# A change to a kernel

A Trainium2 kernel in Tile. Each change is traced through the code before it is run; then its result is given, and at the end why.

## The inputs

From the reference program:

~~~python
D_MODEL = 1024
BATCH = 1
SEQ = 1024
DEPTH = 1
N_NSA_HEADS = 8
NSA_KV_GROUPS = 2
NSA_HEAD_DIM = 64
CMP_LEN = 32
CMP_STRIDE = 16
CMP_HIDDEN = 256
SLC_BLOCK = 64
SLC_TOP_N = 16
WINDOW = 512
N_MLA_HEADS = 8
MLA_NOPE_DIM = 64
MLA_ROPE_DIM = 32
MLA_V_DIM = 64
MLA_Q_LORA = 256
MLA_KV_LORA = 128
ROPE_THETA = 10000.0
MIX_WIDTH = N_NSA_HEADS * NSA_HEAD_DIM + N_MLA_HEADS * MLA_V_DIM
D_FF = -(-8 * D_MODEL // (3 * 256)) * 256
D_PLE = 256
QBLK = 128
ALPHA = (2 * DEPTH) ** 0.25
BETA = (8 * DEPTH) ** -0.25
LN_EPS = 1e-5
RMS_EPS = 1e-6
NEG_INF = -1e30
FORCE_SCORE = 1e6
NSA_KV_W = NSA_KV_GROUPS * NSA_HEAD_DIM
IN_SPLITS = (N_NSA_HEADS * NSA_HEAD_DIM, NSA_KV_W, NSA_KV_W, NSA_KV_W, NSA_KV_W, NSA_KV_W, NSA_KV_W,
             3 * N_NSA_HEADS, MLA_Q_LORA, MLA_KV_LORA, MLA_ROPE_DIM)
D_IN = sum(IN_SPLITS)
kernel_name = 'hybrid_nsa_mla_deepnorm_block'
_first_inputs = setup_inputs
_narrow_inputs = setup_inputs
~~~

The reference program's inputs, by name, type and shape:

~~~text
x: float32 [1, 1024, 1024]
p: float32 [1, 1, 1024, 256]
w_in: float32 [1, 1024, 1720]
w_ck1: float32 [1, 2048, 256]
w_ck2: float32 [1, 256, 64]
pos_ck: float32 [1, 32, 64]
w_cv1: float32 [1, 2048, 256]
w_cv2: float32 [1, 256, 64]
pos_cv: float32 [1, 32, 64]
mla_q_norm: float32 [1, 256]
w_uq: float32 [1, 256, 768]
mla_kv_norm: float32 [1, 128]
w_ukv: float32 [1, 128, 1024]
w_out: float32 [1, 1024, 1024]
ln1_g: float32 [1, 1024]
ln1_b: float32 [1, 1024]
w_up: float32 [1, 1024, 5632]
w_down: float32 [1, 2816, 1024]
ln2_g: float32 [1, 1024]
ln2_b: float32 [1, 1024]
w_ple_gate: float32 [1, 1024, 1024]
w_ple: float32 [1, 256, 1024]
ln3_g: float32 [1, 1024]
ln3_b: float32 [1, 1024]
~~~

## The kernel

This version passes the check below. Parts that the changes do not touch are left out, as marked.

~~~python
import math
import numpy as np
import concourse.bass as bass
import concourse.tile as tile
from concourse import mybir
F32 = mybir.dt.float32
F32R = mybir.dt.float32r
AF = mybir.ActivationFunctionType
OP = mybir.AluOpType
PSUM = bass.MemoryType.PSUM
T = 1024
D = 1024
KT = D // 128
NB = T // 128
DH = 64
NCMP = 63
CSTEP = 16
HID = 256
WIN = 512
FF = 2816
NF = FF // 128
QL = 256
HM = 8
QKD = 96
ALPHA = 2.0 ** 0.25
LN_EPS = 1e-5
RMS_EPS = 1e-6
BIG = 1e33
LOWEST = 1e30
GELU_C = math.sqrt(2.0 / math.pi)
SLOTS = 43
HALVES = 12
DPAIRS = 11
SKEW = 6
PVLAG = 2
CDMA = 1
LATK = (1, 1)
LATQ = (2, 5)
LATV = ((-4, 18), (-1, 20), (-1, 20), (2, 22), (4, 24), (5, 26), (7, 27), (9, 28))
BATCH = ((0, 1), (1, 2), (2, 3), (3, 4))
LATW = (53, 64, 64, 104)
LATA = (67, 4, 1, 3, 4, 7)
LATZ = (109, 113, 117, 118, 121, 122, 125)
QORD = (tuple(range(8)), tuple(range(8))[::-1])
CORD = 12
CAHEAD = 2
OUTW = (3, 7, 9, 11, 13)
OUTD = 1
OUTE = ("pp", "ad", "ap", "pp", "ap", "pp", "pp", "pp")
LAG = 2
SLOT = T
def f(ap):
    return ap.bitcast(F32)
def build(tc, A, out, dbg=None, stop=None):
    with tc.tile_pool(name="sb", bufs=1) as sb, tc.tile_pool(name="dr", bufs=1, space=bass.MemoryType.DRAM) as dr:
        with tc.manual_schedule():
            body(tc, sb, dr, A, out, dbg, stop)
def body(tc, sb, dr, A, out, dbg, stop):
    nc = tc.nc
    pe, act, dve, pool = nc.tensor, nc.scalar, nc.vector, nc.gpsimd
    def dump(name, ap):
        if dbg is not None and name in dbg:
            nc.sync.dma_start(dbg[name], f(ap) if ap.dtype == F32R else ap)
    def slot(dt=F32, n=SLOT):
        return sb.tile([128, SLOT], dt, name="b", tag="b", bufs=SLOTS)[:, :n]
    def kslot(n, dt=F32R):
        return sb.tile([128, 64 + T], dt, name="kk", tag="kk", bufs=4)[:, :n]
    def hslot(dt=F32, n=512):
        return sb.tile([128, 512], dt, name="h", tag="h", bufs=HALVES)[:, :n]
    def small(shape, tag, bufs, dt=F32):
        return sb.tile(shape, dt, name=tag, tag=tag, bufs=bufs)
    psum = {}
    def banks_of(n):
        if psum:
            psum["pool"].release()
            psum.clear()
        if n:
            psum["pool"] = tc.alloc_tile_pool(name="ps", bufs=1, space=PSUM, reuse_waits="tile")
            psum["n"] = n
    def bank():
        return psum["pool"].tile([128, 512], F32, name="p", tag="p", bufs=psum["n"])
    banks_of(8)
    def hi(h, x, eng):
        if eng == "a":
            act.activation(h, x, AF.Copy)
        else:
            pool.tensor_scalar(h, x, 1.0, 1.0, op0=OP.mult, op1=OP.mult)
    def lo(h, l, x, eng):
        if eng == "d":
            dve.tensor_sub(l, x, f(h))
        else:
            pool.tensor_tensor(l, x, f(h), op=OP.subtract)
    def hi_lo(h, l, x, eng="ad"):
        hi(h, x, eng[0])
        lo(h, l, x, eng[1])
    def mm3(ps, ah, al, bh, bl, start, stop, more=False):
        pe.matmul(ps, ah, bh, start=start, stop=False, skip_group_check=more)
        pe.matmul(ps, ah, bl, start=False, stop=False, skip_group_check=more)
        pe.matmul(ps, al, bh, start=False, stop=stop, skip_group_check=more)
    def load_small(name, shape):
        t = sb.tile(shape, F32, name=name)
        nc.sync.dma_start(t, A[name])
        return t
    items = []
    for k in range(0, KT, 2):
        items += [(("x", k), A["xT"][k], T, "ad"),
                  (("B", k), A["wB"][:, k:k + 2, :].rearrange("p k n -> p (k n)"), 768, "pd"),
                  (("x", k + 1), A["xT"][k + 1], T, "ad")]
    for k in range(0, KT, 2):
        items.append((("A", k), A["wA"][:, k:k + 2, :].rearrange("p k n -> p (k n)"), 624, "pd"))
    def proj_item(ct):
        items.append((("T", ct), A["wT"][ct].rearrange("p k n -> p (k n)"), 1024, "pd"))
    for ct in (6, 7):
        proj_item(ct)
    proj_item(0)
    for nm, ct in (("k", 1), ("v", 4)):
        for j in range(0, CSTEP, 4):
            if j == CORD:
                proj_item(ct)
            items.append(((nm, j), A[f"wc{nm}1"][:, j:j + 4, :].rearrange("p j n -> p (j n)"), 1024, "pd"))
    proj_item(5)
    items.append((("w", 2), A["wc2"], 512, "pd"))
    for ct in (2, 3):
        proj_item(ct)
    for k in range(2):
        items.append((("uq", k), A["wuq"][:, k, :], 768, "pd"))
    items.append((("ukv", 0), A["wukv"], 1024, "pd"))
    for k in range(KT):
        items.append((("out", k), A["wout"][k], D, OUTE[k]))
    for k in range(2):
        items.append((("p", k), A["pT"][k], T, "pd"))
        items.append((("ple", k), A["wple"][k], D, "pd"))
    for k in range(KT):
        items.append((("gate", k), A["wgate"][k], D, "pd"))
    where = {it[0]: i for i, it in enumerate(items)}
    assert len(where) == len(items)
    raw, parts = {}, {}
    at = {"dma": 0, "split": 0, "limit": where[("uq", 0)]}
    def room(dt=F32, n=512):
        return hslot(dt, n) if n <= 512 else slot(dt, n)
    def fetch(to):
        while at["dma"] < min(to, at["limit"]):
            key, src, n, eng = items[at["dma"]]
            raw[key] = room(n=n)
            step = n if key[0] != "x" else 512
            for c in range(0, n, step):
                nc.sync.dma_start(raw[key][:, c:c + step], src[:, c:c + step])
            at["dma"] += 1
    def split(to):
        fetch(to)
        while at["split"] < min(to, at["limit"]):
            key, src, n, eng = items[at["split"]]
            r = raw.pop(key)
            h, l = room(F32R, n), room(F32R, n)
            step = n if key[0] != "x" else 512
            for c in range(0, n, step):
                hi_lo(h[:, c:c + step], l[:, c:c + step], r[:, c:c + step], eng)
            parts[key] = (h, l)
            at["split"] += 1
    def split_apart(key):
        def first():
            k, src, n, eng = items[at["split"]]
            assert k == key
            at["limit"] = max(at["limit"], at["split"] + 1)
            fetch(at["split"] + 1)
            parts[key] = room(F32R, n), room(F32R, n)
            hi(parts[key][0], raw[key], eng[0])
            at["split"] += 1
        def second():
            h, l = parts[key]
            lo(h, l, raw.pop(key), items[where[key]][3][1])
        return first, second
    def get(key, ahead=1, dma=3):
        i = where[key] + 1
        split(i + ahead)
        fetch(i + dma)
        return parts.pop(key)
# ... lines 178 to 187 left out
    ident = sb.tile([128, 128], F32, name="ident")
    half = sb.tile([128, 1], F32, name="half")
    gate = sb.tile([128, NB, 24], F32, name="gate")
    kpe = sb.tile([128, NB, 32], F32, name="kpe")
    rstd = sb.tile([128, 2, NB, 2], F32, name="rstd")
    dve.memset(half, -0.5)
    X = {}
# ... lines 195 to 210 left out
    def evac_b(tb, ps):
        t = lat[tb // 2][:, tb % 2, :]
        if tb % 2:
            act.activation(t, ps[:, :384], AF.Copy)
        else:
            dve.tensor_copy(t, ps[:, :384])
    natural("B", 384, evac_b, True)
    nc.sync.dma_start(ident, A["ident"])
    cs = load_small("cs", [128, NB, 64])
    def rms():
        for tb in range(NB):
            sq = hslot(n=QL)
            t = lat[tb // 2][:, tb % 2, :]
            act.activation(sq, t[:, :QL], AF.Square, scale=1.0 / 16.0, accum_out=rstd[:, 0, tb, 0:1])
            act.activation(sq[:, :128], t[:, QL:], AF.Square, accum_out=rstd[:, 0, tb, 1:2])
        dve.tensor_scalar(rstd[:, 0, :, 0], rstd[:, 0, :, 0], 1.0, RMS_EPS, op0=OP.mult, op1=OP.add)
        dve.tensor_scalar(rstd[:, 0, :, 1], rstd[:, 0, :, 1], 1.0 / 128, RMS_EPS, op0=OP.mult, op1=OP.add)
        pool.tensor_tensor(rstd[:, 1, :, :], rstd[:, 0, :, :],
                           half.rearrange("p (a b) -> p a b", a=1).to_broadcast([128, NB, 2]), op=OP.pow)
    VV = [[slot(F32R, T).rearrange("p (t b a d) -> p t b a d", t=4, b=2, a=2) for _ in range(2)] for g in range(2)]
    kg = hslot().rearrange("p (t n) -> p t n", t=NB)
    def evac_a(tb, ps):
        v = ps[:, :256].rearrange("p (b g d) -> p b g d", b=2, g=2)
        V = [VV[g][tb // 4][:, tb % 4] for g in range(2)]
        for g in range(2):
            act.activation(V[g][:, :, 0, :], v[:, :, g, :], AF.Copy)
        act.activation(kg[:, tb, :56], ps[:, 256:312], AF.Copy)
        for g in range(2):
            dve.tensor_sub(V[g][:, :, 1, :], v[:, :, g, :], f(V[g][:, :, 0, :]))
    rms()
    natural("A", 312, evac_a, False)
    def gates_rope():
        act.activation(gate, kg[:, :, 32:56], AF.Exp, scale=-1.0)
        t = hslot().rearrange("p (a t d) -> p a t d", a=2, t=NB)
        dve.tensor_mul(t[:, 0, :, :], kg[:, :, :32], cs[:, :, :32])
        dve.tensor_mul(t[:, 1, :, :16], kg[:, :, 16:32], cs[:, :, 32:48])
        dve.tensor_mul(t[:, 1, :, 16:], kg[:, :, :16], cs[:, :, 48:])
        dve.tensor_add(kpe, t[:, 0, :, :], t[:, 1, :, :])
        dve.tensor_scalar(gate, gate, 1.0, None, op0=OP.add)
        dve.reciprocal(gate, gate)
    gates_rope()
    QS = [None] * 8
    KS = [[None, None], [None, None]]
    KW = [[None, None], [None, None]]
    KC2 = [None, None]
    def evac_q(ct, t0, ps):
        ts = slice(t0, t0 + ps.shape[1])
        rows = [(slice(64 * o, 64 * o + 64), slice(64 - 64 * o, 128 - 64 * o)) for o in (0, 1)]
        sc = [-0.125 * 2.0 ** (2 * ct + o + 1) for o in (0, 1)]
        if t0 == 0:
            QS[2 * ct:2 * ct + 2] = [slot(F32R, T), slot(F32R, T)]
        Q = QS[2 * ct:2 * ct + 2]
        for q, (r, r2), s in zip(Q, rows, sc):
            act.activation(q[r, ts], ps[r, :], AF.Copy, scale=s)
        for q, (r, r2), s in zip(Q, rows, sc):
            dve.scalar_tensor_tensor(q[r2, ts], ps[r, :], s, f(q[r, ts]), op0=OP.mult, op1=OP.subtract)
    def evac_k(K, off):
        def go(ct, t0, ps):
            ts = slice(off + t0, off + t0 + 512)
            if t0 == 0:
                for g in (0, 1):
                    K[g] = [kslot(off + T) if off else slot(F32R, T) for _ in range(2)]
            rows = [(slice(64 * g, 64 * g + 64), slice(64 - 64 * g, 128 - 64 * g)) for g in (0, 1)]
            for i in (0, 1):
                for (h, l), r in zip(K, rows):
                    act.activation(h[r[i], ts], ps[r[0], :], AF.Copy)
            for i in (0, 1):
                for (h, l), r in zip(K, rows):
                    dve.tensor_sub(l[r[i], ts], ps[r[0], :], f(h[r[0], ts]))
        return go
    def evac_c(i):
        def go(ct, t0, ps):
            if t0 == 0:
                KC2[i] = slot(n=T).rearrange("p (g u) -> p g u", g=2)
            us = slice(t0 // 2, t0 // 2 + 256)
            for g in (0, 1):
                src = ps[64 * g:64 * g + 64, :].rearrange("p (u two) -> p two u", two=2)
                for par in (0, 1):
                    dst = KC2[i][64 * par:64 * par + 64, g, us]
                    if par:
                        dve.tensor_copy(dst, src[:, par, :])
                    else:
                        act.activation(dst, src[:, par, :], AF.Copy)
        return go
    def proj_t(ct, evac, between=None, n=512):
        wh, wl = get(("T", ct), 0)
# ... lines 297 to 309 left out
    VC = sb.tile([128, 2, 2, DH], F32R, name="VC")
    blks = {}
    def comp_blk(i, j0):
        js = slice(j0, j0 + 4)
        blk, bh, bl = hslot(n=4 * N2), hslot(F32R, 4 * N2), hslot(F32R, 4 * N2)
        b4 = blk.rearrange("p (j g c) -> p j g c", j=4, g=2)
        for g in range(2):
# ... lines 317 to 319 left out
            dve.tensor_tensor(b4[:, :, g, :], src,
                              cpos[i][:, js].rearrange("p (j o) -> p j o", o=1).to_broadcast([128, 4, NCMP]),
                              op=OP.add)
        hi_lo(bh, bl, blk, "ad")
        blks[i, j0] = bh, bl
    phs = [None, None]
    csteps = [(i, j0) for i in range(2) for j0 in range(0, CSTEP, 4)]
    def comp_prep(n):
        if n < len(csteps):
            i, j0 = csteps[n]
            comp_blk(i, j0)
            split(where["kv"[i], j0] + 1)
    def comp_mm(i):
        def go(q):
            if q == 0:
                phs[i] = bank()
            j0 = 4 * q
            wh, wl = get(("kv"[i], j0), 0, CDMA)
            bh, bl = blks.pop((i, j0))
            for j in range(4):
                bs = slice(j * N2, j * N2 + N2)
                ws = slice(j * HID, j * HID + HID)
                mm3(phs[i][:N2, :HID], bh[:, bs], bl[:, bs], wh[:, ws], wl[:, ws],
                    j0 + j == 0, j0 + j == CSTEP - 1)
            comp_prep(4 * i + q + CAHEAD)
        return go
    def comp_act(ph):
        u = slot(n=4 * HID).rearrange("p (a n) -> p a n", a=4)[:N2]
        p = ph[:N2, :HID]
        act.activation(u[:, 0, :], p, AF.Square)
        dve.tensor_scalar(u[:, 1, :], u[:, 0, :], 0.044715 * GELU_C, GELU_C, op0=OP.mult, op1=OP.add)
        dve.tensor_mul(u[:, 2, :], p, u[:, 1, :])
        act.activation(u[:, 3, :], u[:, 2, :], AF.Tanh)
        dve.tensor_scalar(u[:, 3, :], u[:, 3, :], 0.5, 0.5, op0=OP.mult, op1=OP.add)
        dve.tensor_mul(u[:, 0, :], u[:, 3, :], p)
        return u[:, 0, :]
    def comp_tr(u):
        hh, hl = hslot(F32R, 256), hslot(F32R, 256)
        pt = bank()
        for m in range(2):
            pe.transpose(pt[:, m * 128:m * 128 + N2], u[:, m * 128:m * 128 + 128], ident[:N2, :N2])
        src = pt[:, :256].rearrange("p (m c) -> p m c", m=2)[:, :, :N2].rearrange("p m (g c) -> p m g c", g=2)
        for z in (hh, hl):
            dve.memset(f(z).rearrange("p (n c) -> p n c", c=64)[:, :, 63:], 0.0)
        h4, l4 = [z.rearrange("p (m g c) -> p m g c", m=2, g=2) for z in (hh, hl)]
        for m in range(2):
            act.activation(h4[:, m, :, :NCMP], src[:, m], AF.Copy)
            dve.tensor_sub(l4[:, m, :, :NCMP], src[:, m], f(h4[:, m, :, :NCMP]))
        return hh, hl
    def ahead(key):
        return lambda q: split(where[key] + 1) if q == 0 else None
# ... lines 371 to 383 left out
    for g in range(2):
        act.activation(KS[g][0][:, :64], pk[:, g * 64:g * 64 + 64], AF.Copy)
        dve.tensor_sub(KS[g][1][:, :64], pk[:, g * 64:g * 64 + 64], f(KS[g][0][:, :64]))
    (hh, hl), (w2h, w2l) = hv, (w2h[:, 256:], w2l[:, 256:])
# ... lines 388 to 393 left out
    for g in range(2):
        src = pv[:64, g * 64:g * 64 + 64]
        for r in (slice(0, 64), slice(64, 128)):
            act.activation(VC[r, g, 0, :], src, AF.Copy)
            dve.tensor_sub(VC[r, g, 1, :], src, f(VC[:64, g, 0, :]))
    proj_t(2, evac_q, ahead(("T", 3)))
# ... lines 400 to 407 left out
    MX = {}
    def mix_tile(part, tb):
        if (part, tb // 2) not in MX:
            MX[part, tb // 2] = slot(n=T).rearrange("p (t k q) -> p t k q", t=2, k=4)
        return MX[part, tb // 2][:, tb % 2]
    def fused(W, ps, bias, scale, m):
        dve.tensor_tensor_reduce(out=W, in0=ps, in1=bias, op0=OP.add, op1=OP.min, scale=scale, scalar=LOWEST,
                                 accum_out=m)
    def qk_mm(ps, terms, c0, c1):
        for i, (q, k) in enumerate(terms):
            pe.matmul(ps, q, k[:, c0:c1], start=i == 0, stop=i == len(terms) - 1)
    def scores(W, n, terms, head, bias, scale, st, hbias=None, WH=None):
        S = psum["pool"].tile([128, 2, 512], F32, name="s", tag="s", bufs=2)
# ... lines 421 to 433 left out
        if head:
            fused(WH, ph, hbias, scale, st[:, 0:1])
        m = st[:, 1:2] if head else st[:, 0:1]
        if nch == 1:
            fused(W[:, :n], S[:, 0, off:off + w], bias, scale, m)
        else:
            fused(W[:, :n].rearrange("p (c w) -> p c w", c=2), S[:, :, off:off + w],
                  bias.rearrange("p (c w) -> p c w", c=2), scale, m)
    class Unit:
        def __init__(self, n, head, gates, guard, qk):
            self.n, self.head, self.gates, self.guard, self._qk = n, head, gates, guard, qk
            self.k = 2 if head else 1
        def qk(self, G, i):
            k = self.k
            if G.st is None:
                G.st = small([128, 24], "st", 4)
            self.low, self.sum, self.inv = [G.st[:, (4 * z + i) * k:(4 * z + i + 1) * k] for z in range(3)]
            self.W = slot(n=self.n)
            self.WH = small([128, 64], "wh", 12) if self.head else None
            self.rows = [self.WH, self.W] if self.head else [self.W]
            self._qk(self)
        def ex(self):
            for m, w in enumerate(self.rows):
                act.activation(w, w, AF.Exp, bias=self.low[:, m:m + 1], scale=-1.0,
                               accum_out=self.sum[:, m:m + 1])
        def scale(self):
            for m, w in enumerate(self.rows):
                pool.tensor_scalar(w, w, self.inv[:, m:m + 1],
                                   self.gates[m], op0=OP.mult, op1=OP.mult)
    def nsa_unit(g, hh, qb, br):
        h = 4 * g + hh
# ... lines 465 to 468 left out
        def qk(u):
            q = QS[h][:, qb * 128:qb * 128 + 128]
            if br == 0:
                scores(u.W, n, [(q, KS[g][0]), (q, KS[g][1])], 64, Ds[:, T - n:], slope, u.low,
                       Dc[:, 56 - 8 * qb:120 - 8 * qb], u.WH)
            else:
                scores(u.W, n, [(q, KW[g][0][:, k0 * 128:]), (q, KW[g][1][:, k0 * 128:])], 0,
                       Dw[:, WIN + 128 - n:], slope, u.low)
# ... lines 477 to 480 left out
        def __init__(self, steps, fin):
            self.left, self.fin, self.bank = steps, fin, None
    class Group:
        def __init__(self, units, steps, chain):
            self.units, self.steps, self.chain, self.st = units, steps, chain, None
        def sm(self, i):
            for i0, i1 in BATCH:
                if i1 == i + 1:
                    us = self.units[i0:i1]
                    k = us[0].k
                    s, r = self.st[:, (4 + i0) * k:(4 + i1) * k], self.st[:, (8 + i0) * k:(8 + i1) * k]
                    if us[0].guard:
                        g = s.rearrange("p (u k) -> p u k", k=k)[:, :, 0:1]
                        dve.tensor_scalar(g, g, 1e-30, None, op0=OP.max)
                    dve.reciprocal(r, s)
                    for u in us:
                        u.scale()
    held = []
    def tr(G, s):
        col, rows, u0, v = G.steps[s]
        pt = bank()
        th = hslot(F32R)
        tl = hslot(F32R) if rows == 128 else None
        for i in range(u0, 4):
            u = G.units[i]
            pe.transpose(pt[:rows, i * 128:i * 128 + 128], u.WH if col < 0 else u.W[:, col:col + rows], ident)
        c = slice(u0 * 128, 512)
        if rows == 128:
            th, tl = th[:, c], tl[:, c]
            hi_lo(th, tl, pt[:, c])
        else:
            hi_lo(th[:64, c], th[64:, c], pt[:64, c])
            th = th[:, c]
        held.append((G.chain, v, c, th, tl))
        if s == len(G.steps) - 1:
            for u in G.units:
                u.W = u.WH = u.rows = None
    def pvm():
        ch, v, c, th, tl = held.pop(0)
        start = ch.bank is None
        if start:
            ch.bank = bank()
        ch.left -= 1
        v = v()
        pe.matmul(ch.bank[:, c], v, th, start=start, stop=tl is None and ch.left == 0)
        if tl is not None:
            pe.matmul(ch.bank[:, c], v, tl, start=False, stop=ch.left == 0)
        if ch.left == 0:
            ch.fin(ch.bank)
    def slices(G, nsl):
        n = len(G.steps)
        def sl(a, b):
            def go():
                for s in range(a, b):
                    tr(G, s)
                    while len(held) > PVLAG:
                        pvm()
            return go
        cut = [round(i * n / nsl) for i in range(nsl + 1)]
        return [sl(a, b) for a, b in zip(cut[:-1], cut[1:])]
    def fold(ps):
        t = hslot()[:64, :]
        act.activation(t, ps[64:128, :], AF.Copy)
        return t
    def nsa_fin(g, qb):
        def go(ps):
            t = fold(ps)
            pv4 = ps[:64, :].rearrange("p (a b q) -> p b a q", a=2, b=2)
            t4 = t.rearrange("p (a b q) -> p b a q", a=2, b=2)
            M = mix_tile(0, qb)
            for o in range(2):
                dve.tensor_add(M[64 * o:64 * o + 64, 2 * g:2 * g + 2, :], pv4[:, o], t4[:, o])
        return go
    def mla_fin(h, q0):
        def go(ps):
            t = fold(ps)
            r = slice(64 * (h % 2), 64 * (h % 2) + 64)
            for i in range(0, 4, 2):
                mix_tile(1, q0 + i)
                c = slice(i * 128, i * 128 + 256)
                dve.tensor_add(MX[1, (q0 + i) // 2][r, :, h // 2, :],
                               ps[:64, c].rearrange("p (t q) -> p t q", t=2),
                               t[:, c].rearrange("p (t q) -> p t q", t=2))
        return go
    M = {}
    SC = QKD ** -0.5
    def lat_fetch(key):
        def go():
            at["limit"] = where[key] + 1
            fetch(at["limit"])
        return go
    def lat_weights():
        M["wuq"] = [get(("uq", k), 0, 0) for k in range(2)]
        M["gq"] = load_small("gq", [128, 2])
        M["gkv"] = load_small("gkv", [128, 1])
        M["cT"] = (slot(F32R, T), slot(F32R, T))
    def lat_a(tb):
        def go():
            t = lat[tb // 2][:, tb % 2, :]
            pool.tensor_scalar(t[:, :QL], t[:, :QL], rstd[:, 1, tb, 0:1], 1.0, op0=OP.mult, op1=OP.mult)
            pool.tensor_scalar(t[:, QL:], t[:, QL:], rstd[:, 1, tb, 1:2], 1.0, op0=OP.mult, op1=OP.mult)
        return go
    def lat_b(tb):
        def go():
            t = lat[tb // 2][:, tb % 2, :]
            ts = slice(tb * 128, tb * 128 + 128)
            pt = bank()
            for k in range(3):
                pe.transpose(pt[:, k * 128:k * 128 + 128], t[:, k * 128:k * 128 + 128], ident)
            qh, ql = [hslot(F32R, 256).rearrange("p (k n) -> p k n", k=2) for _ in range(2)]
            ch, cl = M["cT"]
            work = ((qh[:, 0, :], ql[:, 0, :], pt[:, :128], M["gq"][:, 0:1]),
                    (qh[:, 1, :], ql[:, 1, :], pt[:, 128:256], M["gq"][:, 1:2]),
                    (ch[:, ts], cl[:, ts], pt[:, 256:384], M["gkv"][:, 0:1]))
            for h, l, p, g in work:
                act.activation(h, p, AF.Copy, scale=g)
            for h, l, p, g in work:
                dve.scalar_tensor_tensor(l, p, g, f(h), op0=OP.mult, op1=OP.subtract)
            M["qc", tb] = qh, ql
        return go
    def rope(o, a, b):
        dve.tensor_mul(o, a, b)
    def lat_c(tb, i):
        def go():
            qh, ql = M["qc", tb]
            c4 = cs[:, tb, :].rearrange("p (o d) -> p o d", o=1)
            if tb % 2 == 0:
                M["qn", i, tb // 2] = slot(n=768).rearrange("p (t h d) -> p t h d", t=2, h=4)
            qn = M["qn", i, tb // 2][:, tb % 2]
            pq = bank()
            for k in range(2):
                wh, wl = M["wuq"][k]
                c = slice(i * 384, i * 384 + 384)
                mm3(pq[:, :384], qh[:, k, :], ql[:, k, :], wh[:, c], wl[:, c], k == 0, k == 1)
            act.activation(qn.rearrange("p h d -> p (h d)"), pq[:, :384], AF.Copy, scale=-SC)
            t = hslot(n=256).rearrange("p (a h d) -> p a h d", a=2, h=4)
            rope(t[:, 0, :, :], qn[:, :, 64:], c4[:, :, :32].to_broadcast([128, 4, 32]))
            rope(t[:, 1, :, :16], qn[:, :, 80:], c4[:, :, 32:48].to_broadcast([128, 4, 16]))
            rope(t[:, 1, :, 16:], qn[:, :, 64:80], c4[:, :, 48:].to_broadcast([128, 4, 16]))
            dve.tensor_add(qn[:, :, 64:], t[:, 0, :, :], t[:, 1, :, :])
            if i:
                M.pop(("qc", tb))
        return go
    def lat_pe(hf):
        def go():
            if hf == 0:
                M["wkv"] = get(("ukv", 0), 0, 0)
                M["k"] = [(slot(F32R, T), slot(F32R, T)) for _ in range(2)]
            pt = bank()
            for i in range(4):
                pe.transpose(pt[:32, i * 128:i * 128 + 128], kpe[:, 4 * hf + i, :], ident)
            ts = slice(hf * 512, hf * 512 + 512)
            (h0, l0), (h1, l1) = M["k"]
            for h in (h0, h1):
                act.activation(h[64:96, ts], pt[:32, :], AF.Copy)
            for l in (l0, l1):
                dve.tensor_sub(l[64:96, ts], pt[:32, :], f(h0[64:96, ts]))
        return go
    def lat_tri():
        M["tri"] = slot(n=T)
        nc.sync.dma_start(M["tri"], A["tri"])
    def lat_v(b, tb):
        def go():
            if tb % 2 == 0:
                M["v", b, tb // 2] = slot(F32R, T).rearrange("p (t h a d) -> p t h a d", t=2, h=4, a=2)
            V = M["v", b, tb // 2]
            ts = slice(tb * 128, tb * 128 + 128)
            c = slice(512 + b * 256, 768 + b * 256)
            (wh, wl), (ch, cl) = M["wkv"], M["cT"]
            p = bank()
            mm3(p[:, :256], ch[:, ts], cl[:, ts], wh[:, c], wl[:, c], True, True)
            p4 = p[:, :256].rearrange("p (h d) -> p h d", h=4)
            act.activation(V[:, tb % 2, :, 0, :], p4, AF.Copy)
            dve.tensor_sub(V[:, tb % 2, :, 1, :], p4, f(V[:, tb % 2, :, 0, :]))
        return go
    def lat_k(h, hf):
        def go():
            (wh, wl), (ch, cl) = M["wkv"], M["cT"]
            c = slice(h * 64, h * 64 + 64)
            kh, kl = M["k"][h % 2]
            ts = slice(hf * 512, hf * 512 + 512)
            p = bank()
            mm3(p[:64, :], wh[:, c], wl[:, c], ch[:, ts], cl[:, ts], True, True)
            act.activation(kh[:64, ts], p[:64, :], AF.Copy)
            dve.tensor_sub(kl[:64, ts], p[:64, :], f(kh[:64, ts]))
        return go
    def lat_q(h, hf):
        def go():
            if hf == 0:
                M["q", h] = (slot(F32R, T), slot(F32R, T))
            qh, ql = M["q", h]
            p = bank()
            for i in range(4):
                tb = 4 * hf + i
                pe.transpose(p[:QKD, i * 128:i * 128 + 128],
                             M["qn", h // 4, tb // 2][:, tb % 2, h % 4, :], ident)
            ts = slice(hf * 512, hf * 512 + 512)
            act.activation(qh[:QKD, ts], p[:QKD, :], AF.Copy)
            dve.tensor_sub(ql[:QKD, ts], p[:QKD, :], f(qh[:QKD, ts]))
        return go
    def mla_unit(h, qb):
        n = 128 * (qb + 1)
        def qk(u):
            (qh, ql), (kh, kl) = M["q", h], M["k"][h % 2]
            qs = slice(qb * 128, qb * 128 + 128)
            terms = [(qh[:QKD, qs], kh[:QKD, :]), (ql[:QKD, qs], kh[:QKD, :]), (qh[:QKD, qs], kl[:QKD, :])]
            scores(u.W, n, terms, 0, M["tri"][:, T - n:], 1.0, u.low)
        return Unit(n, False, [1.0], False, qk)
    def pipeline(groups, hooks):
        pend = []
        t = 0
        prev = None
        for gi, G in enumerate(groups):
            for i, u in enumerate(G.units):
                u.qk(G, i)
                if prev is not None:
                    prev[0].sm(prev[1])
                for hk in hooks.get((gi, i), []):
                    hk()
                while pend and pend[0][0] <= t:
                    pend.pop(0)[1]()
                u.ex()
                prev = G, i
                t += 1
            for k, s in enumerate(slices(G, 4)):
                pend.append((t + LAG + k, s))
        prev[0].sm(prev[1])
        while pend:
            pend.pop(0)[1]()
        while held:
            pvm()
    groups = []
    for g in range(2):
        for qb in QORD[g]:
            k0 = max(0, qb - 4)
            chain = Chain(2 * qb + 3 - k0, nsa_fin(g, qb))
            for br in range(2):
                units = [nsa_unit(g, hh, qb, br) for hh in range(4)]
                def val(br, g, kb):
                    return lambda: VV[g][kb // 4][:, kb % 4, br, :, :].rearrange("p a d -> p (a d)")
                if br == 0:
                    steps = [(128 * kb, 128, 0, val(0, g, kb)) for kb in range(qb + 1)]
                    steps.append((-1, 64, 0, lambda g=g: VC[:, g, :, :].rearrange("p a d -> p (a d)")))
                    groups.append(Group(units, steps, chain))
                else:
                    steps = [(128 * (kb - k0), 128, 0, val(1, g, kb)) for kb in range(k0, qb + 1)]
                    groups.append(Group(units, steps, chain))
    hooks = {}
    def hook(gi, i, fn):
        hooks.setdefault((gi, i), []).append(fn)
    def lv(h, kb):
        return lambda: M["v", h // 4, kb // 2][:, kb % 2, h % 4, :, :].rearrange("p a d -> p (a d)")
    NG = len(groups)
    def at_unit(n, fn):
        hook(n // 4, n % 4, fn)
    at_unit(LATW[0], lat_fetch(("uq", 1)))
    for key, n in zip((("uq", 0), ("uq", 1), ("ukv", 0)), LATW[1:4]):
        for k, fn in enumerate(split_apart(key)):
            at_unit(n + k, fn)
    at_unit(LATA[0], lat_weights)
    for tb in range(NB):
        n, a, b, c, d = [LATA[0] + round(tb * LATA[1])] + list(LATA[2:])
        at_unit(n + a, lat_a(tb))
        at_unit(n + b, lat_b(tb))
        at_unit(n + c, lat_c(tb, 0))
        at_unit(n + d, lat_c(tb, 1))
    at_unit(LATW[3] - 5, lat_fetch(("ukv", 0)))
    for n, fn in zip(LATZ, (lat_pe(0), lat_pe(1), lat_k(0, 0), lat_k(0, 1), lat_q(0, 0), lat_q(0, 1), lat_tri)):
        at_unit(n, fn)
    for tb in range(NB):
        for b, n in enumerate(LATV[tb]):
            hook(NG + n // 4, n % 4, lat_v(b, tb))
    for h in range(HM):
        if h:
            for hf in range(2):
                hook(NG + 2 * h - 2 + LATK[hf] // 4, LATK[hf] % 4, lat_k(h, hf))
                hook(NG + 2 * h - 2 + LATQ[hf] // 4, LATQ[hf] % 4, lat_q(h, hf))
        for q0 in ((0, 4) if h + 1 < HM else (4, 0)):
            steps = [(kb * 128, 128, max(0, kb - q0), lv(h, kb)) for kb in range(q0 + 4)]
            groups.append(Group([mla_unit(h, q0 + i) for i in range(4)], steps, Chain(q0 + 4, mla_fin(h, q0))))
    hook(NG + 2 * HM - 4, 0, lat_fetch(("out", 0)))
    for k, n in enumerate(OUTW):
        a, b = split_apart(("out", k))
        for z, m in ((a, n), (b, n + OUTD)):
            hook(NG + 2 * HM - 4 + m // 4, m % 4, z)
        if k + 1 < len(OUTW):
            hook(NG + 2 * HM - 4 + n // 4, n % 4, lat_fetch(("out", k + 1)))
    if stop == 1:
        groups = groups[:NG]
    pipeline(groups, hooks)
    M.clear()
    banks_of(8)
    if stop == 1 or stop == 2:
        for part in range(stop):
            for tb in range(NB):
                dump(f"MX{part}{tb}", mix_tile(part, tb))
        banks_of(0)
        return
    class Stats:
        def __init__(self, x):
            self.x, self.s, self.n = x, small([128, 24], "ls", 4), 0
        def add(self, c0, c1):
            self.n += 6
            dve.bn_stats(self.s[:, self.n:self.n + 6], self.x[:, c0:c1])
        def done(self):
            s = self.s
            dve.bn_aggr(s[:, 0:2], s[:, 6:6 + self.n])
            dve.tensor_scalar(s[:, 2:3], s[:, 1:2], LN_EPS, None, op0=OP.add)
            pool.tensor_tensor(s[:, 3:4], s[:, 2:3], half, op=OP.pow)
            return s[:, 0:1], s[:, 3:4], s[:, 4:5]
    def norm_a(x, st=None):
        if st is None:
            st = Stats(x)
            for c in (0, 512):
                st.add(c, c + 512)
        mean, rs, nm = st.done()
        pool.tensor_scalar(nm, mean, -1.0, rs, op0=OP.mult, op1=OP.mult)
        act.activation(x, x, AF.Identity, scale=rs, bias=nm)
    def norm_b(x, gb, eng="p"):
        dve.tensor_mul(x, x, gb[0])
        if eng == "p":
            pool.tensor_tensor(x, x, gb[1], op=OP.add)
        else:
            dve.tensor_add(x, x, gb[1])
    def load_ln(i):
        r = []
        for n in (f"ln{i}_g", f"ln{i}_b"):
            t = slot(n=D)
            a = A[n]
            nc.sync.dma_start(t, bass.AP(tensor=a.tensor, offset=a.offset, ap=[[0, 128], [1, D]]))
            r.append(t)
        return r
    tail = where["p", 0]
    at["limit"] = tail
    ln = load_ln(1)
    WO = [get(("out", k), 0, 2) for k in range(KT)]
    acc = [None] * NB
    XR, MH = {}, {}
    x1d = [dr.tile([128, D], F32, name=f"x1d{tb}") for tb in range(NB)]
    def out_load(tb):
        XR[tb] = slot(n=D)
        nc.sync.dma_start(XR[tb], A["x"][tb * 128:tb * 128 + 128, :])
    def out_split(tb):
        mh, ml = slot(F32R, T), slot(F32R, T)
        for part in range(2):
            c = slice(part * 512, part * 512 + 512)
            hi_lo(mh[:, c], ml[:, c], mix_tile(part, tb).rearrange("p k q -> p (k q)"))
        MH[tb] = mh, ml
    def out_proj(tb):
        mh, ml = MH.pop(tb)
        xr = XR.pop(tb)
        acc[tb] = slot(n=D)
        halves = [slice(c, c + 512) for c in (0, 512)]
        ps = [bank(), bank()]
        todo = [(k, c) for c in range(2) for k in range(KT)]
        if tb == NB - 1:
            todo.sort()
        for k, c in todo:
            ks = slice(k * 128, k * 128 + 128)
            mm3(ps[c], mh[:, ks], ml[:, ks], WO[k][0][:, halves[c]], WO[k][1][:, halves[c]], k == 0, k == KT - 1)
        st = Stats(acc[tb])
        for c in range(2):
            a = acc[tb][:, halves[c]]
            dve.scalar_tensor_tensor(a, xr[:, halves[c]], ALPHA, ps[c], op0=OP.mult, op1=OP.add)
            st.add(c * 512, c * 512 + 512)
        mean, rs, nm = st.done()
        pool.tensor_scalar(nm, mean, -1.0, rs, op0=OP.mult, op1=OP.mult)
        return rs, nm
    XQ = {}
    BF = [[None, None], [None, None]]
    TX = {}
    def tr_x1(tb):
        hf, q = tb // 4, tb % 4
        two = None if hf == 0 else kslot(T, F32)
        for b in range(2):
            p = bank()
            for i in range(4):
                k = 4 * b + i
                pe.transpose(p[:, i * 128:i * 128 + 128], acc[tb][:, k * 128:k * 128 + 128], ident)
            if hf == 0:
                if q % 2 == 0:
                    BF[b][q // 2] = slot(n=T)
                d = BF[b][q // 2][:, q % 2 * 512:q % 2 * 512 + 512]
            else:
                d = two[:, b * 512:b * 512 + 512]
            act.activation(d, p, AF.Copy)
            TX[tb, "22" if hf and b else ("11", "21")[b] if hf == 0 else "12"] = d
    def t_sums(tb):
        b11, b21, b12, b22 = TX[tb - 4, "11"], TX[tb - 4, "21"], TX.pop((tb, "12")), TX[tb, "22"]
        t2 = hslot()
        dve.tensor_sub(b11, b12, b11)
        dve.tensor_sub(t2, b22, b11)
        TX.update({(tb, "t1"): b11, (tb, "t2"): t2, (tb, "t3"): b12, (tb, "t4"): b21})
        if tb < NB - 2:
            t_more(tb, pool)
    def t_more(tb, eng):
        b12, b21, b22, t2 = [TX[tb, nm] for nm in ("t3", "t4", "22", "t2")]
        eng.tensor_tensor(b12, b22, b12, op=OP.subtract)
        eng.tensor_tensor(b21, b21, t2, op=OP.subtract)
    def put(tb, nm):
        q = tb % 4
        if nm not in XQ:
            XQ[nm] = [[slot(F32R, T).rearrange("p (k t) -> p k t", k=2) for _ in range(2)] for _ in range(2)]
        x3 = TX[tb, nm].rearrange("p (k t) -> p k t", k=4)
        dst = [[a[:, :, q * 128:q * 128 + 128] for a in XQ[nm][kp]] for kp in range(2)]
        for kp in range(2):
            act.activation(dst[kp][0], x3[:, 2 * kp:2 * kp + 2, :], AF.Copy)
        for kp in range(2):
            dve.tensor_sub(dst[kp][1], x3[:, 2 * kp:2 * kp + 2, :], f(dst[kp][0]))
    RAW, SS, WP7 = {}, {}, {}
    def g_fetch(i):
        RAW["g", i] = slot(n=D)
        nc.sync.dma_start(RAW["g", i], A["wup"][i, :, 0, :])
    def u_fetch(i):
        if i < NF:
            RAW[i] = [slot(n=D), slot(n=D)]
            for j in range(2):
                (act if 0 < i < 3 else nc.sync).dma_start(RAW[i][j], A["wup"][i, :, j, :])
    def u_sum(i, part):
        if i >= NF:
            return
        g, u = RAW[i]
        a11, a21, a22 = g[:, :512], u[:, :512], u[:, 512:]
        t = SS[i, part] = slot(n=T)
        if part == 0:
            pool.tensor_tensor(t[:, :512], a21, a22, op=OP.add)
            pool.tensor_tensor(t[:, 512:], t[:, :512], a11, op=OP.subtract)
        else:
            pool.tensor_tensor(t[:, :512], a11, a21, op=OP.subtract)
            pool.tensor_tensor(t[:, 512:], g[:, 512:], SS[i, 0][:, 512:], op=OP.subtract)
    def u_split(i, what):
        if i >= NF:
# ... lines 913 to 921 left out
        ps = {"g": (1, 2), "s12": (5, 6), "s34": (7, 3)}[what]
# ... lines 923 to 926 left out
    XOF = {1: "11", 2: "21", 3: "22", 4: "t4", 5: "t1", 6: "t2", 7: "t3"}
    BK = {}
    hd = [[dr.tile([128, 512], F32, name=f"hd{m}_{n}") for n in range(1, 8)] for m in range(DPAIRS)]
    td = [[dr.tile([128, 512], F32, name=f"td{m}_{n}") for n in range(1, 5)] for m in range(DPAIRS)]
    CO, HA = {}, {}
    def u_prod(i, n):
        key = (i, {1: "x", 6: "x", 5: "x", 3: "x", 2: "y", 7: "z", 4: "z"}[n])
        first = n in (1, 2, 7)
        if first:
            BK[key] = bank()
        ps = BK[key]
        wh, wl = WP7.pop((i, n))
        for k in range(4):
            xh, xl = [a[:, k % 2, :] for a in XQ[XOF[n]][k // 2]]
            c = slice(k * 128, k * 128 + 128)
            mm3(ps, wh[:, c], wl[:, c], xh, xl, first and k == 0, k == 3, not first)
    def u_evac(i, n):
        if n in (1, 6, 5):
            t = CO[i, n] = hslot()
            act.activation(t, BK[i, "x"], AF.Copy)
            if n == 5:
                dve.tensor_add(t, t, BK[i, "z"])
# ... lines 949 to 953 left out
        elif n == 3:
            t = hslot()
            act.activation(t, BK.pop((i, "x")), AF.Silu)
            h = CO.pop((i, 5))
# ... lines 958 to 964 left out
    def keep_h(i, hf, h):
        HA[i, hf] = h
        n = {(0, 0): 1, (1, 0): 2, (1, 1): 4}.get((i % 2, hf))
        if n:
            nc.sync.dma_start(hd[i // 2][n - 1], h)
    def hpair(m):
        if m == DPAIRS - 1:
            return hslot(), hslot()
        s = kslot(T, F32)
        return s[:, :512], s[:, 512:]
    def h_sums(m):
        a11, a21, a12, a22 = HA.pop((2 * m, 0)), HA.pop((2 * m, 1)), HA.pop((2 * m + 1, 0)), HA.pop((2 * m + 1, 1))
        s1, s2 = hpair(m)
        pool.tensor_tensor(s1, a21, a22, op=OP.add)
        nc.sync.dma_start(hd[m][4], s1)
        pool.tensor_tensor(s2, s1, a11, op=OP.subtract)
        nc.sync.dma_start(hd[m][5], s2)
        pool.tensor_tensor(a11, a11, a21, op=OP.subtract)
        nc.sync.dma_start(hd[m][6], a11)
        pool.tensor_tensor(a12, a12, s2, op=OP.subtract)
        nc.sync.dma_start(hd[m][2], a12)
    WD = {}
    def d_fetch(m):
        if m < DPAIRS:
            WD[m] = [slot(n=D), slot(n=D)]
            for j in range(2):
                nc.sync.dma_start(WD[m][j], A["wdown"][2 * m + j])
    def d_sums(m):
# ... lines 993 to 997 left out
        t1, t2, t3, t4 = ta[:, :512], ta[:, 512:], tb_[:, :512], tb_[:, 512:]
        pool.tensor_tensor(t1, b12, b11, op=OP.subtract)
        nc.sync.dma_start(td[m][0], t1)
        pool.tensor_tensor(t2, b22, t1, op=OP.subtract)
        nc.sync.dma_start(td[m][1], t2)
        pool.tensor_tensor(t3, b22, b12, op=OP.subtract)
        nc.sync.dma_start(td[m][2], t3)
        pool.tensor_tensor(t4, b21, t2, op=OP.subtract)
        nc.sync.dma_start(td[m][3], t4)
    seq = [(i, n) for i in range(SKEW) for n in (1, 2)]
# ... lines 1008 to 1015 left out
    def at_pos(k, fn, *args):
        todo.setdefault(max(k, -1), []).append((fn, args))
# ... lines 1018 to 1041 left out
        for tb in tbs:
            at_pos(k, put, tb, nm)
    def jobs(k):
        for fn, args in todo.pop(k, []):
            fn(*args)
    def x1_done(tb):
        norm_b(acc[tb], ln, "d")
        nc.sync.dma_start(x1d[tb], acc[tb])
# ... lines 1050 to 1052 left out
    for tb in range(NB):
# ... lines 1054 to 1070 left out
        if tb == NB - 1:
            t_sums(tb - 1)
            u_split(1, "g")
        act.activation(acc[tb], acc[tb], AF.Identity, scale=nrm[0], bias=nrm[1])
        if 1 <= tb <= 4:
            put(tb - 1, "11")
# ... lines 1077 to 1079 left out
    WO = None
# ... lines 1081 to 1083 left out
    for tb in (4, 5, 6):
# ... lines 1085 to 1087 left out
        for tb in range(NB):
# ... lines 1089 to 1091 left out
    ORDER = (1, 2, 6, 5, 3, 7, 4)
    units = [(n, m) for n in ORDER for m in range(DPAIRS)]
    RW, UN = {}, {}
    DEEP = 30
    def d_load(k):
        if k < len(units):
            n, m = units[k]
            t = RW[k] = slot(n=T) if k % 2 and k < DEEP else kslot(T, F32)
            nc.sync.dma_start(t[:, :512], hd[m][n - 1])
            if n in (1, 2, 3):
                src = A["wdown"][2 * m + (n > 1)][:, (n == 3) * 512:(n == 3) * 512 + 512]
            else:
                src = td[m][{5: 0, 6: 1, 7: 2, 4: 3}[n]]
            nc.sync.dma_start(t[:, 512:], src)
    def d_split(k):
        if k < len(units):
            h, l = slot(F32R, T), slot(F32R, T)
            hi_lo(h, l, RW.pop(k))
            UN[k] = h, l
# ... lines 1111 to 1138 left out
    def ln2_row(tb):
        norm_a(acc[tb])
    X2 = {}
    def tr_x2(tb):
        h, l = slot(F32R, T), slot(F32R, T)
        for b in range(2):
            p = bank()
            for i in range(4):
                k = 4 * b + i
                pe.transpose(p[:, i * 128:i * 128 + 128], acc[tb][:, k * 128:k * 128 + 128], ident)
            c = slice(b * 512, b * 512 + 512)
            act.activation(h[:, c], p, AF.Copy)
            dve.tensor_sub(l[:, c], p, f(h[:, c]))
        X2[tb] = (h, l)
# ... lines 1153 to 1157 left out
    NR = {}
    def ln2_step(tb, what):
        if what == 0:
            st = Stats(acc[tb])
            for c in (0, 512):
                st.add(c, c + 512)
            mean, rs, nm = st.done()
            pool.tensor_scalar(nm, mean, -1.0, rs, op0=OP.mult, op1=OP.mult)
            NR[tb] = rs, nm
        elif what == 1:
            act.activation(acc[tb], acc[tb], AF.Identity, scale=NR[tb][0], bias=NR[tb][1])
        else:
            norm_b(acc[tb], ln2, "d")
    for tb in range(4):
        for what, d in ((0, 0), (1, 2), (2, 3)):
            more.setdefault(base + 5 * tb + d, []).append((ln2_step, tb, what))
    XB, YB = {}, {}
    XAT = (2, 4, 6, 8, 13, 15, 17, 19)
    for k, (n, m) in enumerate(units):
        if m == 0:
            if n in (1, 2, 7):
                B = [bank() for _ in range(4)]
                if n == 1:
                    XB = B
                else:
                    YB = B
            B = YB if n in (2, 7, 4) else XB
# ... lines 1185 to 1198 left out
        if m == DPAIRS - 1:
            lft, rgt = slice(0, 512), slice(512, D)
            for b in range(4):
                x, y = acc[b], acc[4 + b]
                if n in (1, 6, 5, 3):
                    o = {1: x[:, lft], 6: y[:, lft], 5: y[:, rgt], 3: x[:, rgt]}[n]
                    dve.scalar_tensor_tensor(o, o, ALPHA, B[b], op0=OP.mult, op1=OP.add)
                elif n != 7:
                    o = {2: x[:, lft], 4: y[:, lft]}[n]
# ... lines 1208 to 1211 left out
            if n == 3:
                XB = None
    YB = B = None
    assert not more, more
    E = {}
    def embed(tb):
        ts = slice(tb * 128, tb * 128 + 128)
        for c in range(2):
            cs_ = slice(c * 512, c * 512 + 512)
            e = E[tb, c] = bank()
            for k in range(2):
                mm3(e, PT[k][0][:, ts], PT[k][1][:, ts], WP[k][0][:, cs_], WP[k][1][:, cs_], k == 0, k == 1)
    def gated(tb):
# ... lines 1225 to 1227 left out
        for c0, c1 in ((0, 512), (512, D)) if tb + 1 < NB else ((0, 512), (512, 768), (768, D)):
            g = bank()[:, :c1 - c0]
            for k in range(KT):
                ks = slice(k * 128, k * 128 + 128)
                mm3(g, xh[:, ks], xl[:, ks], WG[k][0][:, c0:c1], WG[k][1][:, c0:c1], k == 0, k == KT - 1)
            m = hslot(n=c1 - c0)
            act.activation(m, g, AF.Sigmoid)
            dve.tensor_mul(m, m, E[tb, c0 // 512][:, c0 % 512:c0 % 512 + c1 - c0])
            dve.scalar_tensor_tensor(x[:, c0:c1], x[:, c0:c1], ALPHA, m, op0=OP.mult, op1=OP.add)
            st.add(c0, c1)
        E.pop((tb, 0)), E.pop((tb, 1))
        if tb + 1 < NB:
# ... lines 1240 to 1243 left out
        for c in halves:
            dve.scalar_tensor_tensor(x[:, c], x[:, c], mean, ln3[0][:, c], op0=OP.subtract, op1=OP.mult)
        for c in halves:
            dve.scalar_tensor_tensor(x[:, c], x[:, c], rs, ln3[1][:, c], op0=OP.mult, op1=OP.add)
            nc.sync.dma_start(out[tb * 128:tb * 128 + 128, c], x[:, c])
    def store(tb):
        norm_b(acc[tb], ln3, "d" if tb == NB - 2 else "p")
        nc.sync.dma_start(out[tb * 128:tb * 128 + 128, :], acc[tb])
    tr_x2(0)
    tr_x2(1)
    PT, WP = [None] * 2, [None] * 2
# ... lines 1255 to 1258 left out
    WG = [get(("gate", k), 0, 0) for k in range(KT)]
    norm_a(acc[4])
    norm_b(acc[4], ln2)
    for tb in range(NB):
# ... lines 1263 to 1273 left out
def consts():
    o = {"ident": np.eye(128, dtype=np.float32)}
    inv = (np.float32(10000.0) ** (-np.arange(16, dtype=np.float32) / np.float32(16))).astype(np.float32)
    ang = (np.arange(T, dtype=np.float32)[:, None] * inv[None, :]).astype(np.float64)
    co, si = np.cos(ang).astype(np.float32), np.sin(ang).astype(np.float32)
    cs = np.concatenate([co, co, -si, si], -1)
    o["cs"] = np.ascontiguousarray(cs.reshape(NB, 128, 64).transpose(1, 0, 2))
    i = np.arange(128)[:, None]
    d = i + 896 - np.arange(T)[None, :]
# ... lines 1283 to 1290 left out
def layouts(I):
# ... lines 1292 to 1307 left out
    o["wc2"] = c(np.concatenate([a, a, b, b], -1).reshape(128, 2, 2, 2, DH).transpose(0, 2, 1, 3, 4).reshape(128, 512))
    o["wuq"] = c(I["w_uq"][0].reshape(2, 128, HM * QKD).transpose(1, 0, 2))
    a = I["w_ukv"][0].reshape(128, HM, 2, 64)
    o["wukv"] = c(a.transpose(0, 2, 1, 3).reshape(128, 1024))
    o["gq"] = c(I["mla_q_norm"][0].reshape(2, 128).T)
# ... lines 1313 to 1324 left out
def kernel(**inputs):
    import concourse.bacc as bacc
    from concourse.bass_utils import run_bass_kernel_spmd
    arrays = layouts({k: np.asarray(v) for k, v in inputs.items()})
    nc = bacc.Bacc("TRN2", target_bir_lowering=False, num_devices=1, dynamic_dma_scratch_size=1024)
    A = {n: nc.dram_tensor("in_" + n, a.shape, mybir.dt.from_np(a.dtype), kind="ExternalInput").ap()
         for n, a in arrays.items()}
    out = nc.dram_tensor("out", (T, D), F32, kind="ExternalOutput").ap()
    with tile.TileContext(nc) as tc:
        build(tc, A, out)
    r = run_bass_kernel_spmd(nc, [{"in_" + n: a for n, a in arrays.items()}], core_ids=[0])
    return r.results[0]["out"].reshape(1, T, D)
~~~

## The check

Each version is built for the chip and then run in the instruction-level simulator with its race detector on. The run must end, and the outputs must be finite and agree with the reference within bounds. A version can fail by a data race, a semaphore race, a deadlock, NaN or inf, wrong values, a read of memory that it has not written, or a refusal by the build. The simulator fills memory that was never written with NaN and refuses most reads of bytes that still belong to an earlier tile. Tile gives a tile its slot at its first write; tiles of one tag take their slots in the order in which the code first writes them, while other ready work may be reordered; a deadlock over slots is found when the kernel is built.

## Change 1, to the kernel above

~~~diff
--- before.py
+++ after.py
@@ -598,28 +598,31 @@
                 dve.scalar_tensor_tensor(l, p, g, f(h), op0=OP.mult, op1=OP.subtract)
             M["qc", tb] = qh, ql
         return go
-    def rope(o, a, b):
-        dve.tensor_mul(o, a, b)
     def lat_c(tb, i):
         def go():
             qh, ql = M["qc", tb]
-            c4 = cs[:, tb, :].rearrange("p (o d) -> p o d", o=1)
-            if tb % 2 == 0:
-                M["qn", i, tb // 2] = slot(n=768).rearrange("p (t h d) -> p t h d", t=2, h=4)
-            qn = M["qn", i, tb // 2][:, tb % 2]
+            if i == 0:
+                M["qn", tb] = slot(n=HM * QKD).rearrange("p (h d) -> p h d", h=HM)
+            qn = M["qn", tb]
             pq = bank()
             for k in range(2):
                 wh, wl = M["wuq"][k]
                 c = slice(i * 384, i * 384 + 384)
                 mm3(pq[:, :384], qh[:, k, :], ql[:, k, :], wh[:, c], wl[:, c], k == 0, k == 1)
-            act.activation(qn.rearrange("p h d -> p (h d)"), pq[:, :384], AF.Copy, scale=-SC)
-            t = hslot(n=256).rearrange("p (a h d) -> p a h d", a=2, h=4)
-            rope(t[:, 0, :, :], qn[:, :, 64:], c4[:, :, :32].to_broadcast([128, 4, 32]))
-            rope(t[:, 1, :, :16], qn[:, :, 80:], c4[:, :, 32:48].to_broadcast([128, 4, 16]))
-            rope(t[:, 1, :, 16:], qn[:, :, 64:80], c4[:, :, 48:].to_broadcast([128, 4, 16]))
-            dve.tensor_add(qn[:, :, 64:], t[:, 0, :, :], t[:, 1, :, :])
+            act.activation(qn[:, 4 * i:4 * i + 4, :].rearrange("p h d -> p (h d)"), pq[:, :384], AF.Copy, scale=-SC)
             if i:
                 M.pop(("qc", tb))
+        return go
+    def lat_r(tb):
+        def go():
+            c4 = cs[:, tb, :].rearrange("p (o d) -> p o d", o=1)
+            qn = M["qn", tb]
+            t = hslot().rearrange("p (a h d) -> p a h d", a=2, h=HM)
+            for o, a, b, n in ((t[:, 0, :, :], qn[:, :, 64:], c4[:, :, :32], 32),
+                               (t[:, 1, :, :16], qn[:, :, 80:], c4[:, :, 32:48], 16),
+                               (t[:, 1, :, 16:], qn[:, :, 64:80], c4[:, :, 48:], 16)):
+                pool.tensor_tensor(o, a, b.to_broadcast([128, HM, n]), op=OP.mult)
+            pool.tensor_tensor(qn[:, :, 64:], t[:, 0, :, :], t[:, 1, :, :], op=OP.add)
         return go
     def lat_pe(hf):
         def go():
@@ -673,7 +676,7 @@
             for i in range(4):
                 tb = 4 * hf + i
                 pe.transpose(p[:QKD, i * 128:i * 128 + 128],
-                             M["qn", h // 4, tb // 2][:, tb % 2, h % 4, :], ident)
+                             M["qn", tb][:, h, :], ident)
             ts = slice(hf * 512, hf * 512 + 512)
             act.activation(qh[:QKD, ts], p[:QKD, :], AF.Copy)
             dve.tensor_sub(ql[:QKD, ts], p[:QKD, :], f(qh[:QKD, ts]))
@@ -744,6 +747,7 @@
         at_unit(n + b, lat_b(tb))
         at_unit(n + c, lat_c(tb, 0))
         at_unit(n + d, lat_c(tb, 1))
+        at_unit(n + d + 1, lat_r(tb))
     at_unit(LATW[3] - 5, lat_fetch(("ukv", 0)))
     for n, fn in zip(LATZ, (lat_pe(0), lat_pe(1), lat_k(0, 0), lat_k(0, 1), lat_q(0, 0), lat_q(0, 1), lat_tri)):
         at_unit(n, fn)
~~~

### Trace

1. The diff, hunk by hunk.
   - `rope` is removed. `lat_c` now writes one `M["qn", tb]` tile per row block, `slot(n=HM * QKD)` = 768 columns of tag "b". Before, there was one tile per head half and pair of blocks.
   - `lat_r(tb)` is new. It does four `pool.tensor_tensor` instructions on `qn`, `cs` and an `hslot` of 512 columns.
   - `lat_q` now reads `M["qn", tb][:, h, :]`.
   - `lat_r` is hooked at `n + d + 1`.
   - No semaphore is written by hand, and no new PSUM tile appears.

2. Shapes. `HM * QKD` = 768 fits a slot of 1024. `qn[:, 4*i:4*i+4, :]` is 4·96 = 384 contiguous columns, matching `pq[:, :384]`. The rope temporary is 2·8·32 = 512, exactly one `hslot`. The broadcasts are [128, 8, 32] and [128, 8, 16]. These close.

3. Are the pool operands legal? `qn`, `cs` and `t` are all in SBUF. The Trainium skill's PSUM page bars GpSimd from PSUM, but `pq` is still evacuated by `act.activation`. All operands start at partition 0 and span the same 128 partitions, so each Q7 core reads only partitions that it wrote itself. Closed.

4. Are the rope values right? `t[:, 0]` = all 32 rope columns × `cs[:32]`. `t[:, 1, :, :16]` = columns 80..95 × `cs[32:48]`. `t[:, 1, :, 16:]` = columns 64..79 × `cs[48:]`. The sum goes back to columns 64 and up. These are the former products, now over 8 heads instead of 4.

5. Who writes `qn` before `lat_r` and `lat_q` read it? For tb=0: `lat_c(0,0)` at unit 71, `lat_c(0,1)` at 74, `lat_r(0)` at 75. For tb=7: n = 95, so 99, 102 and 103. The first `lat_q` is at 121. Each block's `qn` key exists and is fully written. Tile orders the accesses. Closed.

6. Does the regrouping change slot demand? Both versions have eight `qn` tiles when `lat_c` ends. The old tiles were filled two per pair of blocks, the new ones one per block, so growth up to there is no larger. The lifetimes differ, though.
   - Old: the four i=0 tiles serve heads 0 to 3 only. Their last reads are `lat_q(3, 0)` and `lat_q(3, 1)`, hooked at `NG + 2*h - 2 + LATQ[hf] // 4`: MLA units 18 and 21, counting from group `NG`.
   - New: every tile holds all eight heads, so all eight live until `lat_q(7, ...)`, units 50 and 53.

7. Does a slot go back at the last access, or only at `M.clear()`? `M["q", h]` is never popped. Sixteen q slots, 8 `qn`, 8 `v`, 8 `MX`, 2 `cT`, 2 `wkv`, 4 `k` and `tri` would be 49 against `SLOTS = 43`. The passing kernel therefore relies on release after the last access, and the extended lifetime costs four slots from unit 21 on.

8. Which allocations follow? `LATV` puts the b=1 tiles at units 18, 20, 24 and 27 (tb = 0, 2, 4, 6), just where the old i=0 tiles became free. The b=0 tiles are still needed by head 3.

9. Lifetimes of `W`. Group j ends at unit count 4j+4, and its slices run at 4j+6 to 4j+9, after that unit's `qk` and hooks. With `q0` = 4 there are 8 steps, two per slice. Unit 0 is last read at kb=4 and unit 1 at kb=5, both in slice 2. Units 2 and 3 are last read in slice 3. With `q0` = 0 each slice frees one unit.

10. Unit 20 in the new code:
    - `MX` 8, `cT` 2, `wkv` 2, `k` 4, `tri` 1, `v` b=0 4, `qn` 8, q of heads 2 and 3 4, `v` b=1 1: 34.
    - `W`: four of group 3, four of group 4, one of group 5: 43 in all.

    The tb=2 `v` tile makes 44. Slice 2 of group 3 follows at the same unit, and its transposes on PE can run before the blocked ACT write. One bank for the chain, one for that `p` and two for `pt` suffice. So this shortage alone may be survivable.

11. Unit 27 (group 6, head 3, `q0` = 0). Head 2's q went back after unit 23, and head 4's q took two slots at unit 26.
    - 17 fixed (`MX`, `cT`, `wkv`, `k`, `tri`), `v` 4 + 3, `qn` 8, q 4: 36.
    - `W`: group 5 all four (its slice 2 is due at 28), group 6 units 24, 25 and 26: 7. Sum 43.

    The `W` of unit 27 is the 44th, `v` tb=6 the 45th, and unit 28's `W` the 46th. In the old code the same three moments give 40, 41 and 42, under 43, which agrees with the constant.

12. Can anything free a slot while unit 27's `fused` waits on DVE? Head 3's q is read until unit 31. `v` b=0, `k`, `cT`, `wkv`, `qn` and `MX` are all read later. Group 6's own `W` tiles wait for slices after group 5's. Only slice 2 of group 5 (kb=4, 5) can free one.

13. Can PE reach kb=4? In code order PE meets `lat_v` tb=6, slice 1 (kb=2, 3, with the chain's first `pvm`), the qk of unit 28, then kb=4. The two-bank "s" tiles with `bufs=2` take four of the eight banks on the Trainium skill's PSUM page, leaving at most four for "p".
    - The `p` of `lat_v` tb=6 is held: its V write needs a slot behind unit 27's `W` in first-write order.
    - `pt` of kb=2 and of kb=3 are held: each needs `dve.tensor_sub` of `hi_lo`, queued behind the waiting `fused`.
    - The chain's bank for group 5 is held until its last `pvm`.

    That is four banks. The transpose of kb=4 needs a fifth.

14. Could those evacuations pass the `fused`? They are later instructions of the same engine, and the body runs under `tc.manual_schedule()`. The skill's PSUM page calls VectorE and ScalarE strict FIFO queues. The cycle is: `fused` of unit 27 waits for a slot, the slot for kb=4's transpose, that transpose for a bank, and the bank for a DVE instruction behind `fused`.

15. Other places. The `hslot` of `lat_r` is one short-lived tile of 12 per block, replacing two. The omitted part of `scores` does not bear on the "b" count, since `W` comes from the printed `slot(n=self.n)`.

16. Weighing: values, operands and ordering close. The certain difference is four slots held through heads 4 to 7 in a schedule with one spare at unit 28. The demand reaches 44 at unit 27 with no reachable release, so the forecast is a slot deadlock found when the kernel is built. The remaining doubt is how far the builder may reorder DVE work.

Verdict before the run: it deadlocks (chance of passing: 7 in 100).

### Result

The version deadlocked.

~~~text
DeadlockException: Deadlock detected!
Tile b_5924 (needed by I-5929, InstCustomDveAnt from kernel.py::414) is waiting for a slot of tag 'b' (without tag= or offset=, a tile's tag is its name) of pool 'sb' (bufs=43); all of that tag's slots are held by b_1804, b_2115, b_2528, b_3022, b_3202, b_3203, b_3330, b_3509, b_3657, b_3825, b_3973, b_4130, b_4278, b_4424, b_4563, b_4564, b_4687, b_4688, b_4689, b_4690, b_5036, b_5061, b_5085, b_5194, b_5272, b_5390, b_5392, b_5543, b_5545, b_5605, b_5612, b_5613, b_5681, b_5698, b_5727, b_5763, b_5792, b_5819, b_5827, b_5845, b_5874, b_5888, b_5889.
Tile p_5975 (needed by I-5976, InstMatmult from kernel.py::97) is waiting for a slot of tag 'p' (without tag= or offset=, a tile's tag is its name) of pool 'ps' (bufs=4); all of that tag's slots are held by p_5933, p_5939, p_5948, p_5951.
If the tiles on a line above must be live at the same time, raise bufs= for their tag or give some of them another tag.
  line 1337, in kernel: with tile.TileContext(nc) as tc:
~~~

## Trying a fix

Steps 6 and 11 to 14 found it: `b_5924` is unit 27's `W`, written by `fused` I-5929 with all 43 slots held. `p_5975` refines step 13: it is `lat_v(1, 7)` at unit 28, ahead of kb=4. Head-half `qn` tiles return the four slots.

~~~diff
--- before.py
+++ after.py
@@ -602,7 +602,7 @@
         def go():
             qh, ql = M["qc", tb]
-            if i == 0:
-                M["qn", tb] = slot(n=HM * QKD).rearrange("p (h d) -> p h d", h=HM)
-            qn = M["qn", tb]
+            if tb % 2 == 0:
+                M["qn", i, tb // 2] = slot(n=768).rearrange("p (t h d) -> p t h d", t=2, h=4)
+            qn = M["qn", i, tb // 2][:, tb % 2]
             pq = bank()
             for k in range(2):
@@ -610,5 +610,5 @@
                 c = slice(i * 384, i * 384 + 384)
                 mm3(pq[:, :384], qh[:, k, :], ql[:, k, :], wh[:, c], wl[:, c], k == 0, k == 1)
-            act.activation(qn[:, 4 * i:4 * i + 4, :].rearrange("p h d -> p (h d)"), pq[:, :384], AF.Copy, scale=-SC)
+            act.activation(qn.rearrange("p h d -> p (h d)"), pq[:, :384], AF.Copy, scale=-SC)
             if i:
                 M.pop(("qc", tb))
@@ -617,11 +617,13 @@
         def go():
             c4 = cs[:, tb, :].rearrange("p (o d) -> p o d", o=1)
-            qn = M["qn", tb]
-            t = hslot().rearrange("p (a h d) -> p a h d", a=2, h=HM)
-            for o, a, b, n in ((t[:, 0, :, :], qn[:, :, 64:], c4[:, :, :32], 32),
-                               (t[:, 1, :, :16], qn[:, :, 80:], c4[:, :, 32:48], 16),
-                               (t[:, 1, :, 16:], qn[:, :, 64:80], c4[:, :, 48:], 16)):
-                pool.tensor_tensor(o, a, b.to_broadcast([128, HM, n]), op=OP.mult)
-            pool.tensor_tensor(qn[:, :, 64:], t[:, 0, :, :], t[:, 1, :, :], op=OP.add)
+            t8 = hslot().rearrange("p (a h d) -> p a h d", a=2, h=HM)
+            for i in range(2):
+                qn = M["qn", i, tb // 2][:, tb % 2]
+                t = t8[:, :, 4 * i:4 * i + 4, :]
+                for o, a, b, n in ((t[:, 0, :, :], qn[:, :, 64:], c4[:, :, :32], 32),
+                                   (t[:, 1, :, :16], qn[:, :, 80:], c4[:, :, 32:48], 16),
+                                   (t[:, 1, :, 16:], qn[:, :, 64:80], c4[:, :, 48:], 16)):
+                    pool.tensor_tensor(o, a, b.to_broadcast([128, 4, n]), op=OP.mult)
+                pool.tensor_tensor(qn[:, :, 64:], t[:, 0, :, :], t[:, 1, :, :], op=OP.add)
         return go
     def lat_pe(hf):
@@ -677,5 +679,5 @@
                 tb = 4 * hf + i
                 pe.transpose(p[:QKD, i * 128:i * 128 + 128],
-                             M["qn", tb][:, h, :], ident)
+                             M["qn", h // 4, tb // 2][:, tb % 2, h % 4, :], ident)
             ts = slice(hf * 512, hf * 512 + 512)
             act.activation(qh[:QKD, ts], p[:QKD, :], AF.Copy)
~~~

The four i=0 tiles again end with head 3's `lat_q`, units 18 and 21, so the counts at units 27 and 28 return to 40, 41 and 42 of 43. The rope stays on Pool in `lat_r`, with one `hslot` per block. While the blocks are built, an even block takes its second `qn` slot one block earlier than in the failing version, as the passing kernel did. The remaining risk is Pool's order around that moment. Chance of passing: 90 in 100.

The patched version passed the check.

The pass confirms the slot cure and that Pool's order in `lat_r` closes; the patched version was not run on a chip. It cures the fault and adds no dependency beyond the tiles' own. The rope stays on Pool. Given up are the one `qn` tile per block and the four-instruction form: `lat_r` now issues eight Pool instructions per block. The printed code shows no other place to mend.

## Why change 1 failed

Equal tile counts do not mean equal lifetimes: a tile's slot returns only after the last access to any part of it, so each tile lives as long as its latest head. The layout `M["qn", i, tb // 2]` protected these lines: it holds four heads of two blocks, so half of the eight tiles end with head 3's `lat_q` at units 18 and 21, before the later `v` tiles and the `W` tiles of head 3's groups need the room.

On a chip. The build stops while the instructions are being ordered, so no program exists and nothing reaches a chip.

The trace in hindsight. The forecast was right. Step 11 decided it: its 43 live slots, with unit 27's `W` the 44th, agree with the message's list. Step 13 errs: "In code order PE meets `lat_v` tb=6, slice 1", the qk of unit 28, "then kb=4" omits `lat_v(1, 7)`, hooked at unit 28. Its `mm3` is the fifth bank request, so "The transpose of kb=4 needs a fifth" is false; PE stops before it, and step 14's cycle shifts likewise. The four bank holders fit. Step 3's "reads only partitions that it wrote itself" is false for `qn`, written by ACT, and `cs`, loaded by DMA. The first result settles the doubt about DVE reordering and step 10's unit 20 shortage, which was survived. The patched version's pass bears out step 6: ending four `qn` tiles with head 3 was enough.

To carry over. When tiles are regrouped so that one now serves more consumers, recount live slots at every later allocation from each tile's last access, even if the number of tiles is unchanged, and include every hook between the blocked write and the work that would free a slot.
